# A change to a kernel

A Trainium2 kernel in Tile. Each change is traced through the code before it is run; then its result is given, and at the end why.

## The inputs

From the reference program:

~~~python
D_MODEL = 1024
BATCH = 1
SEQ = 512
DEPTH = 2
N_A_LAYERS = DEPTH // 2
N_B_LAYERS = DEPTH - N_A_LAYERS
SSM_GROUP = 16
SSM_GROUPS = D_MODEL // SSM_GROUP
SSM_STATE = 64
DT_MIN = 1e-3
DT_MAX = 1e-1
HEAD_DIM = 64
N_HEADS = D_MODEL // HEAD_DIM
DILATED_BRANCHES = ((128, 1), (512, 4), (2048, 16))
N_BRANCHES = len(DILATED_BRANCHES)
BRANCH_WIDTH = N_HEADS * HEAD_DIM
Q_WIDTH = N_BRANCHES * BRANCH_WIDTH
D_FF = 4 * D_MODEL
BLOCK = 128
EPS = 1e-6
NEG = -1e30
kernel_name = "yoco_s5_dilated_attn_hybrid"
_drawn_inputs = setup_inputs
def setup_inputs(seed: int = 0) -> dict:
    key = jax.random.key(seed)
    ks = jax.random.split(key, 24)
    f32 = jnp.float32
    def nrm(k, shape, std):
        return jax.random.normal(k, shape, f32) * std
    n_idx = jnp.arange(SSM_STATE, dtype=f32)
    gp = (N_A_LAYERS, SSM_GROUPS, SSM_STATE)
    return {
        "x": nrm(ks[0], (BATCH, SEQ, D_MODEL), 1.0),
        "c": nrm(ks[1], (BATCH, D_MODEL), 1.0),
        "ln_g": 1.0 + nrm(ks[2], (DEPTH, 2, D_MODEL), 0.02),
        "ada_w": nrm(ks[3], (DEPTH, 2, D_MODEL, 3 * D_MODEL), 0.5 * D_MODEL ** -0.5),
        "ada_b": nrm(ks[4], (DEPTH, 2, 3 * D_MODEL), 0.02),
        "ssm_lam_re": -0.5 + nrm(ks[5], gp, 0.01),
        "ssm_lam_im": math.pi * n_idx + nrm(ks[6], gp, 0.01),
        "ssm_log_dt": jax.random.uniform(ks[7], (N_A_LAYERS, SSM_GROUPS), f32, math.log(DT_MIN), math.log(DT_MAX)),
        "ssm_b_re": nrm(ks[8], gp + (SSM_GROUP,), (2 * SSM_GROUP) ** -0.5),
        "ssm_b_im": nrm(ks[9], gp + (SSM_GROUP,), (2 * SSM_GROUP) ** -0.5),
        "ssm_c_re": nrm(ks[10], (N_A_LAYERS, SSM_GROUPS, SSM_GROUP, SSM_STATE), 0.5),
        "ssm_c_im": nrm(ks[11], (N_A_LAYERS, SSM_GROUPS, SSM_GROUP, SSM_STATE), 0.5),
        "ssm_d": nrm(ks[12], (N_A_LAYERS, D_MODEL), 1.0),
        "ssm_w_glu": nrm(ks[13], (N_A_LAYERS, D_MODEL, 2 * D_MODEL), D_MODEL ** -0.5),
        "kv_g": 1.0 + nrm(ks[14], (D_MODEL,), 0.02),
        "kv_ada_w": nrm(ks[15], (D_MODEL, 2 * D_MODEL), 0.5 * D_MODEL ** -0.5),
        "kv_ada_b": nrm(ks[16], (2 * D_MODEL,), 0.02),
        "w_kv": nrm(ks[17], (D_MODEL, 2 * Q_WIDTH), D_MODEL ** -0.5),
        "attn_w_q": nrm(ks[18], (N_B_LAYERS, D_MODEL, Q_WIDTH), D_MODEL ** -0.5),
        "attn_w_o": nrm(ks[19], (N_B_LAYERS, BRANCH_WIDTH, D_MODEL), BRANCH_WIDTH ** -0.5),
        "mlp_w1": nrm(ks[20], (DEPTH, D_MODEL, D_FF), D_MODEL ** -0.5),
        "mlp_w2": nrm(ks[21], (DEPTH, D_FF, D_MODEL), D_FF ** -0.5),
        "final_g": 1.0 + nrm(ks[22], (D_MODEL,), 0.02),
    }
def setup_inputs(seed=0):
    import zlib
    import numpy as np
    out = dict(_drawn_inputs(seed))
    spreads = {}
    factors = {'ln_g': 4.254, 'ssm_lam_re': 8.0, 'kv_g': 8.0, 'kv_ada_b': 8.0, 'final_g': 2.835}
    for name, (base, spread) in spreads.items():
        noise = np.random.default_rng([zlib.crc32(name.encode()), seed]).standard_normal(out[name].shape)
        drawn = base * np.exp(spread * noise) if base else spread * noise
        out[name] = __import__('jax').numpy.asarray(drawn.astype(out[name].dtype))
    for name, factor in factors.items():
        out[name] = (out[name] * factor).astype(out[name].dtype)
    return out
~~~

## The kernel

This version passes the check below. Parts that the changes do not touch are left out, as marked.

~~~python
import math
from contextlib import ExitStack
import concourse.bass as bass
import concourse.tile as tile
from concourse import mybir
from concourse._compat import with_exitstack
F32 = mybir.dt.float32
F32R = mybir.dt.float32r
AF = mybir.ActivationFunctionType
ALU = mybir.AluOpType
P = 128
D = 1024
KT = D // P
T = 512
FF = 4 * D
L = 8
NC = T // L
GI = 32
EPS = 1e-6
MAGIC = 1.5 * 2.0 ** 23
TWO_PI_1 = 6.28125
TWO_PI_2 = 0.0019350051879882812
TWO_PI_3 = 2.0 * math.pi - TWO_PI_1 - TWO_PI_2
NEG = -1e30
C_ID = 0
C_ONE = 128
# ... lines 27 to 33 stand in the diff
    c = np.zeros((P, C_N), np.float32)
    i = np.arange(P)
    c[i, C_ID + i] = 1.0
    c[:, C_ONE:C_ONE + P] = 1.0
    c[i, C_SWAP + i] = 1.0
    c[i, C_SWAP + (i + 64) % P] = 1.0
    c[:, C_SG] = np.where(i < 64, -1.0, 1.0)
    c[:, C_SG + 1] = -c[:, C_SG]
    for e in range(2):
# ... lines 43 to 48 stand in the diff
    for qb in range(4):
        n = 32 * (qb + 1)
        jq = (qb * 32 + ii)[:, None]
        jk = np.arange(n)[None]
        m2 = jk <= jq
        m3 = m2 & ((jq - jk) % 4 == 0)
        dist = (4 * ii + r)[:, None] - np.arange(P)[None]
        parts = [m2, m3, dist >= 0] + ([dist + P <= P] if qb else [])
        ms.append(np.where(np.concatenate(parts, 1), 0.0, NEG).astype(np.float32))
    return {"cst": c, "msk": np.concatenate(ms, 1)}
class Trunk:
# ... lines 60 to 66 left out
    def t(self, shape, tag, bufs=1, dt=F32):
        self.n += 1
        return self.sb.tile(shape, dt, name=f"{tag}_{self.n}", tag=tag, bufs=bufs)
    def w(self, shape, dt=F32):
        return self.t(shape, "W", 13, dt)
    def hid(self, shape, dt=F32):
        return self.t(shape, "hid", 4, dt)
    def mm_ps(self):
        self.n += 1
        return self.ps.tile([P, 512], F32, name=f"mm{self.n}", tag="mm", bufs=4)
    def aux_ps(self):
        self.n += 1
        return self.ps.tile([P, 512], F32, name=f"aux{self.n}", tag="aux", bufs=4)
    def setup(self):
        nc, a = self.nc, self.a
        self.cst = self.t([P, C_N], "cst")
        nc.sync.dma_start(self.cst, a["cst"])
        self.ident = self.cst[:, C_ID:C_ID + P]
        self.ones = self.cst[:, C_ONE:C_ONE + P]
        self.swap = self.cst[:, C_SWAP:C_SWAP + P]
        self.eps = self.t([P, 1], "eps")
        nc.vector.memset(self.eps, EPS)
        crow = self.t([KT, P], "crow")
        nc.sync.dma_start(crow, a["c"][0].rearrange("(k p) -> k p", p=P))
        pt = self.aux_ps()
        nc.tensor.transpose(pt[:, 0:KT], crow, self.ident[0:KT, 0:KT])
        ex = self.t([P, KT], "cex")
        nc.scalar.activation(ex, pt[:, 0:KT], AF.Exp, scale=-1.0)
        nc.vector.tensor_scalar(ex, ex, 1.0, None, ALU.add)
        nc.vector.reciprocal(ex, ex)
        self.cs = self.t([P, KT], "cs")
        nc.vector.tensor_tensor(self.cs, pt[:, 0:KT], ex, ALU.mult)
    def vectors(self):
        nc, a = self.nc, self.a
        self.vec = {}
        rows = [("ln_g", a["ln_g"].rearrange("l n (k p) -> (l n k) p", p=P), 32),
                ("kv_g", a["kv_g"].rearrange("(k p) -> k p", p=P), 8),
                ("final_g", a["final_g"].rearrange("(k p) -> k p", p=P), 8),
                ("kv_b", a["kv_ada_b"].rearrange("(k p) -> k p", p=P), 16),
                ("ada_b", a["ada_b"].rearrange("l n (k p) -> (l n k) p", p=P), 96)]
        groups = [rows[:4], rows[4:]]
        for gi, grp in enumerate(groups):
            n = sum(r[2] for r in grp)
            nat = self.t([n, P], f"vnat{gi}")
            o = 0
            for _, ap, m in grp:
                nc.sync.dma_start(nat[o:o + m], ap)
                o += m
            pt = self.aux_ps()
            nc.tensor.transpose(pt[:, 0:n], nat, self.ident[0:n, 0:n])
            col = self.t([P, n], f"vcol{gi}")
            nc.vector.tensor_copy(col, pt[:, 0:n])
            o = 0
            for name, _, m in grp:
                self.vec[name] = col[:, o:o + m]
                o += m
    def load_x(self):
        nc, a = self.nc, self.a
        xn = [self.hid([P, 4, 512]) for _ in range(2)]
        xv = a["x"][0].rearrange("(c i l) (s f) -> i s c l f", i=2, l=4, s=2)
        for i in range(2):
            for s in range(2):
                nc.sync.dma_start(xn[i][s * 64:(s + 1) * 64], xv[i, s])
        self.x_nat = xn
        self.h = [self.t([P, T], f"h{k}") for k in range(KT)]
# ... lines 132 to 145 stand in the diff
            nc.scalar.activation(junk, xn[l // 4][:, l % 4], AF.Square, accum_out=ss[:, l:l + 1])
        pt = self.aux_ps()
        nc.tensor.matmul(pt[:, 0:L], self.swap, ss, start=True, stop=True)
# ... lines 149 to 206 stand in the diff
        eng.tensor_tensor(outr, outr, tmp, ALU.subtract)
        eng.tensor_tensor(outi, ar, bi, ALU.mult)
        eng.tensor_tensor(tmp, ai, br, ALU.mult)
        eng.tensor_tensor(outi, outi, tmp, ALU.add)
    def ssm_params(self):
        nc, a = self.nc, self.a
        v = nc.vector
        G = 64
        ld = self.t([G, 1], "ld")
        nc.sync.dma_start(ld, a["ssm_log_dt"][0].unsqueeze(1))
        lam = self.t([G, 2, G], "lam")
# ... lines 218 to 235 stand in the diff
        (LR, LI, CS, SN, R8, CR, CI) = [q[:, i] for i in range(7)]
        x = qx[0:G, 14:24]
        (RD, TH, X0, X1, X2, X3, RR, C0, S0, X4) = [x[:, i] for i in range(10)]
        def two(y):
            return y.unsqueeze(1).broadcast_to([G, 2, G])
        v.tensor_scalar(RD, lre, ld, None, ALU.mult)
        v.tensor_scalar(TH, lim, ld, None, ALU.mult)
        nc.scalar.activation(RR, RD, AF.Exp)
        nc.scalar.activation(R8, two(RD), AF.Exp, scale=float(L))
        v.tensor_scalar(X0, TH, 1.0 / (2.0 * math.pi), MAGIC, ALU.mult, ALU.add)
        v.tensor_scalar(X0, X0, -MAGIC, None, ALU.add)
        for cst in (TWO_PI_1, TWO_PI_2, TWO_PI_3):
            v.scalar_tensor_tensor(TH, X0, -cst, TH, ALU.mult, ALU.add)
        v.tensor_scalar(TH, TH, 3.1415925, -3.1415925, ALU.min, ALU.max)
        nc.scalar.activation(X1, TH, AF.Sin, scale=0.5)
# ... lines 251 to 253 left out
        v.tensor_tensor(X2, X2, X3, ALU.add)
        v.reciprocal(X2, X2)
        v.tensor_tensor(X1, X1, X1, ALU.mult)
        v.tensor_scalar(C0, X1, -2.0, 1.0, ALU.mult, ALU.add)
# ... lines 258 to 262 left out
        v.tensor_scalar(X0, l1, -1.0, None, ALU.add)
        v.tensor_tensor(X1, X0, lre, ALU.mult)
        v.tensor_tensor(X3, l2, lim, ALU.mult)
        v.tensor_tensor(X1, X1, X3, ALU.add)
        v.tensor_tensor(CR, two(X1), two(X2), ALU.mult)
        v.tensor_tensor(X1, l2, lre, ALU.mult)
        v.tensor_tensor(X3, X0, lim, ALU.mult)
        v.tensor_tensor(X1, X1, X3, ALU.subtract)
        v.tensor_tensor(CI, two(X1), two(X2), ALU.mult)
        pt = self.aux_ps().rearrange("p (i g) -> p i g", g=G)
        for i in range(7):
            nc.tensor.transpose(pt[:, i], q[:, i].rearrange("g s n -> g (s n)"), self.ident[0:G, 0:G])
        pw = self.w([P, 4, 8, G])
        pwr, pwi, pcr, pci = [pw[:, i] for i in range(4)]
# ... lines 277 to 284 stand in the diff
            v.tensor_copy(rq[rows], pt[rows, 2:5, s * GI:(s + 1) * GI])
        n = 1
        while n < 8:
            br = pwr[:, n - 1:n].broadcast_to([P, n, G])
# ... lines 289 to 333 stand in the diff
        et = ew[:, 0:32].rearrange("p x g -> p (x g)").rearrange("p (g x) -> p g x", g=GI)
        src = (rq[:, 0], rq[:, 1])
        for j in range(3):
            self.cmul(eng, sq[:, j, 0], sq[:, j, 1], src[0], src[1], src[0], src[1], et[:, :, j])
            src = (sq[:, j, 0], sq[:, j, 1])
        eng.memset(er[:, :, 0], 1.0)
        eng.memset(ei[:, :, 0], 0.0)
        eng.tensor_copy(er[:, :, 1], src[0])
        eng.tensor_copy(ei[:, :, 1], src[1])
        n = 1
        while n < NC - 1:
            m = min(n, NC - 1 - n)
            br = er[:, :, n:n + 1].broadcast_to([P, GI, m])
            bi = ei[:, :, n:n + 1].broadcast_to([P, GI, m])
            self.cmul(eng, er[:, :, n + 1:n + m + 1], ei[:, :, n + 1:n + m + 1],
# ... lines 349 to 398 stand in the diff
                for q_ in range(4):
                    g = j * 4 + q_
                    o = pk[q_ * 32:(q_ + 1) * 32, j]
                    if i == 0:
                        nc.tensor.matmul(o, bz[:, g, 16:48], q[:, g, 0:8].rearrange("p l c -> p (l c)"),
                                         start=True, stop=False)
                    elif i == 1:
                        nc.tensor.matmul(o[:, 16:], bz[:, g, 0:32], q[:, g, 0:7].rearrange("p l c -> p (l c)"),
                                         start=False, stop=False)
# ... lines 408 to 414 stand in the diff
            if z0:
# ... lines 416 to 430 stand in the diff
            for gi in range(8):
                for s in range(2):
                    nc.tensor.matmul(d[s * 64:(s + 1) * 64, gi], pT[:, s * 8 + gi, i * 64:(i + 1) * 64],
# ... lines 434 to 441 stand in the diff
        v.tensor_tensor(zr, zr, tm, ALU.add)
        v.tensor_tensor(zi, di, er, ALU.mult)
        v.tensor_tensor(tm, dr, ei, ALU.mult)
        v.tensor_tensor(zi, zi, tm, ALU.subtract)
# ... lines 446 to 467 stand in the diff
                gi = hb * 4 + jj
                for s in range(2):
                    g = s * 8 + gi
                    nc.tensor.matmul(py[s * 64:(s + 1) * 64, jj], ut[:, gi, s * 64:(s + 1) * 64],
# ... lines 472 to 481 stand in the diff
            pt = self.aux_ps().rearrange("p (r s c) -> p r s c", r=4, s=2)
            for r in range(4):
                nc.tensor.transpose(pt[:, r], y[:, hb * 4 + r].rearrange("p g c -> p (g c)"), self.ident)
            for s in range(2):
                zv = z[s].rearrange("p (c l) -> p l c", l=L)
                nc.scalar.activation(zv[:, hb * 4:hb * 4 + 4], pt[:, :, s, :], AF.Gelu_apprx_tanh)
        uz = self.t([P, 4, T], f"uz{ft}", dt=F32R)
        for s in range(2):
            uh, ul = uz[:, 2 * s], uz[:, 2 * s + 1]
            nc.scalar.copy(uh, z[s])
            nc.vector.tensor_tensor(ul, z[s], uh.bitcast(F32), ALU.subtract)
            self.z[ft + 4 * s] = (uh, ul)
    def weights(self, aps):
        nc = self.nc
        raw = self.w([P, KT, 256])
# ... lines 497 to 501 left out
        wh = self.w([P, KT, 256], F32R)
        wl = self.w([P, KT, 256], F32R)
        nc.scalar.copy(wh, raw)
        nc.vector.tensor_tensor(wl, raw, wh.bitcast(F32), ALU.subtract)
        return wh, wl
    def linear(self, w, u, outs, order=range(KT)):
        nc = self.nc
        wh, wl = w
        for i, o in enumerate(outs):
            cs = slice(i * P, (i + 1) * P)
            for k in order:
                uh, ul = u[k]
                nc.tensor.matmul(o, wh[:, k, cs], uh, start=(k == order[0]), stop=False)
                nc.tensor.matmul(o, wh[:, k, cs], ul, start=False, stop=False)
                nc.tensor.matmul(o, wl[:, k, cs], uh, start=False, stop=(k == order[-1]))
# ... lines 517 to 519 left out
    def h_add(self, k, src, gate, stats):
        nc = self.nc
        nc.vector.scalar_tensor_tensor(self.h[k], src, gate[:, k:k + 1], self.h[k], ALU.mult, ALU.add)
        if stats:
            self.square(k)
    def square(self, k):
# ... lines 526 to 529 left out
        else:
            t = self.t([P, T], "sg", 2)
            nc.scalar.activation(t, self.h[k], AF.Square)
            nc.vector.tensor_tensor(self.sq, self.sq, t, ALU.add)
    def glu(self, gate):
        nc = self.nc
        w = self.a["ssm_w_glu"][0]
        u = [self.z[k] for k in range(KT)]
        for ob in range(KT):
            wt = self.weights([w[:, ob * P:(ob + 1) * P], w[:, D + ob * P:D + (ob + 1) * P]])
            pv, pg = self.mm_ps(), self.mm_ps()
            self.linear(wt, u, [pv, pg], (0, 4, 1, 5, 2, 6, 3, 7))
            sg = self.t([P, T], "sg", 2)
            nc.scalar.activation(sg, pg, AF.Sigmoid)
            nc.vector.tensor_tensor(sg, pv, sg, ALU.mult)
            self.h_add(ob, sg, gate, True)
            self.side(2)
    def rstd(self):
        nc = self.nc
        pt = self.mm_ps()
        nc.tensor.matmul(pt, self.ones, self.sq, start=True, stop=True)
        r = self.t([P, T], "rstd")
        nc.scalar.activation(r, pt, AF.Sqrt, bias=self.eps, scale=1.0 / D)
        nc.vector.reciprocal(r, r)
        return r
    def gain(self, g, scale, tag):
        o = self.t([P, KT], tag)
        self.nc.vector.scalar_tensor_tensor(o, scale, 1.0, g, ALU.add, ALU.mult)
        return o
    def modulate(self, r, g, shift, uh, ul):
        nc = self.nc
        for k in range(KT):
            t = self.t([P, T], "sg", 2)
# ... lines 563 to 566 left out
    def u_tiles(self):
        uz = [self.t([P, 4, T], f"uz{k}", dt=F32R) for k in range(4)]
        return [uz[k % 4][:, k // 4 * 2] for k in range(KT)], [uz[k % 4][:, k // 4 * 2 + 1] for k in range(KT)]
    def mlp(self, layer, r, ada):
        nc = self.nc
        a = self.a
        lng = self.vec["ln_g"][:, (layer * 2 + 1) * 8:(layer * 2 + 2) * 8]
# ... lines 574 to 577 left out
        for q in range(4):
            hh = [self.hid([P, 4, T], F32R) for _ in range(2)]
            hl = [self.hid([P, 4, T], F32R) for _ in range(2)]
            for c in range(4):
                c0 = q * D + c * 256
                wt = self.weights([w1[:, c0:c0 + 256]])
# ... lines 584 to 595 left out
            for c in range(4):
                wt = self.weights([w2[q * D:(q + 1) * D, c * 256:c * 256 + 256]])
# ... lines 598 to 604 left out
        self.msk = self.t([P, sum(M_W)], "msk", dt=mybir.dt.bfloat16)
# ... lines 606 to 608 left out
    def attn_unit(self, qb, hd, kq, v, po, pt_sb):
# ... lines 610 to 621 left out
        for b in (1, 2):
# ... lines 623 to 625 left out
            for r in range(4):
                nc.tensor.matmul(ps[r * 32:(r + 1) * 32, (b - 1) * n:b * n], qv[rows, r, qb * 32:(qb + 1) * 32],
                                 kv_[rows, r, 0:n], start=True, stop=True,
                                 tile_position=(hd % 2 * 64, r * 32))
        o = sum(M_W[:qb])
        st = self.t([P, 4], "st", 4)
# ... lines 632 to 638 left out
        pp = self.aux_ps().rearrange("p (i x) -> p i x", i=4)
# ... lines 640 to 643 left out
        pt = pt_sb.rearrange("p (i x) -> p i x", i=4)
# ... lines 645 to 658 left out
    def attention(self, r, adaq, adakv):
        nc, a = self.nc, self.a
        gq = self.gain(self.vec["ln_g"][:, 16:24], adaq[:, 8:16], "gq")
# ... lines 662 to 672 left out
        def proj_v(quad):
            v = []
            for b in range(3):
                wt = self.weights([wk[:, 3 * D + b * D + quad * 256:3 * D + b * D + quad * 256 + 256]])
# ... lines 677 to 680 left out
                for half in range(2):
                    ps = self.mm_ps().rearrange("p (t n) -> p t n", t=2)
                    for j in range(2):
                        tb = half * 2 + j
# ... lines 685 to 696 left out
        def proj_kq(pair):
            ta = self.w([P, 4, T])
            tb_ = self.w([P, 4, T])
            kq = [(ta[:, 0], ta[:, 1]), (ta[:, 2], ta[:, 3]), (tb_[:, 0], tb_[:, 1])]
            for b in range(3):
                c0 = b * D + pair * P
                wt = self.weights([wk[:, c0:c0 + P], wq[:, c0:c0 + P]])
                pk, pq = self.mm_ps(), self.mm_ps()
                self.linear((wt[0][:, :, 0:P], wt[1][:, :, 0:P]), ukv, [pk])
                self.linear((wt[0][:, :, P:], wt[1][:, :, P:]), uq, [pq])
                nc.scalar.copy(kq[b][0], pk)
# ... lines 708 to 713 left out
        def attn(pair, kq, pts, v):
            po = self.aux_ps()
            i = 0
            for qb in range(4):
                for hd in (2 * pair, 2 * pair + 1):
                    self.attn_unit(qb, hd, kq, v, po, pts[i % 2])
                    i += 1
            o = self.t([P, T], f"h{pair}")
            nc.vector.tensor_copy(o.rearrange("p (b i r) -> p b r i", b=4, r=4),
                                  po.rearrange("p (b r i) -> p b r i", b=4, r=4))
# ... lines 724 to 726 left out
        for pair in range(KT):
# ... lines 728 to 735 left out
        for k in range(KT):
            nc.scalar.copy(oh[k], ow[k])
            nc.vector.tensor_tensor(ol[k], ow[k], oh[k].bitcast(F32), ALU.subtract)
        uo = list(zip(oh, ol))
        self.h = [self.t([P, T], f"h{k}") for k in range(KT)]
        for k in range(KT):
            nc.sync.dma_start(self.h[k], hs[k])
        for c in range(4):
            wt = self.weights([wo[:, c * 256:c * 256 + 256]])
            ps = [self.mm_ps(), self.mm_ps()]
            self.linear(wt, uo, ps)
            for j in range(2):
                self.h_add(c * 2 + j, ps[j], adaq[:, 16:24], True)
    def final(self, r):
        nc = self.nc
        g = self.vec["final_g"]
        f = []
        for k in range(KT):
            if k % 4 == 0:
                ft = self.w([P, 4, T])
            t = ft[:, k % 4]
            nc.vector.scalar_tensor_tensor(t, self.h[k], g[:, k:k + 1], r, ALU.mult, ALU.mult)
            f.append(t)
        for tb in range(4):
            o = self.w([P, D])
            for hf in range(2):
                pt = self.aux_ps().rearrange("p (k x) -> p k x", k=4)
                for k in range(4):
                    nc.tensor.transpose(pt[:, k], f[hf * 4 + k][:, tb * P:(tb + 1) * P], self.ident)
                cp = nc.scalar.copy if hf else nc.vector.tensor_copy
                cp(o[:, hf * 512:(hf + 1) * 512], pt.rearrange("p k x -> p (k x)"))
            nc.sync.dma_start(self.out[0, tb * P:(tb + 1) * P], o)
    def ada_jobs(self, w, ncols, b, tag):
        nc = self.nc
        o = self.t([P, ncols // P], tag)
        def job(c0):
            raw = self.w([P, KT, 256])
            nc.sync.dma_start(raw, w[:, c0:c0 + 256].rearrange("(k p) n -> p k n", p=P))
            acc = self.t([P, 256], "aacc", 2)
            nc.vector.tensor_scalar(acc, raw[:, 0], self.cs[:, 0:1], None, ALU.mult)
            for k in range(1, KT):
                nc.vector.scalar_tensor_tensor(acc, raw[:, k], self.cs[:, k:k + 1], acc, ALU.mult, ALU.add)
            pa = self.aux_ps()
            for j in range(2):
                nc.tensor.matmul(pa[:, j:j + 1], acc[:, j * P:(j + 1) * P], self.ones[:, 0:1], start=True, stop=True)
            k0 = c0 // P
            nc.vector.tensor_tensor(o[:, k0:k0 + 2], pa[:, 0:2], b[:, k0:k0 + 2], ALU.add)
        for c0 in range(0, ncols, 256):
            self.jobs.append(lambda c0=c0: job(c0))
        return o
    def run(self):
        nc, a = self.nc, self.a
# ... lines 788 to 813 stand in the diff
            return
        self.side(len(self.jobs))
        adaq = self.ada_jobs(a["ada_w"][1, 0], 3 * D, ab[:, 48:72], "ada10")
        adakv = self.ada_jobs(a["kv_ada_w"], 2 * D, self.vec["kv_b"], "adakv")
        ada11 = self.ada_jobs(a["ada_w"][1, 1], 3 * D, ab[:, 72:96], "ada11")
        self.mlp(0, self.rstd(), ada01)
        if stop == "h2":
            return
        self.side(len(self.jobs))
        self.masks()
        self.attention(self.rstd(), adaq, adakv)
        if stop == "h3":
            return
        self.mlp(1, self.rstd(), ada11)
        if stop == "h4":
            return
        self.final(self.rstd())
# ... lines 831 to 833 left out
_INS = ["x", "c", "ln_g", "ada_w", "ada_b", "ssm_lam_re", "ssm_lam_im", "ssm_log_dt", "ssm_b_re", "ssm_b_im",
        "ssm_c_re", "ssm_c_im", "ssm_d", "ssm_w_glu", "kv_g", "kv_ada_w", "kv_ada_b", "w_kv",
        "attn_w_q", "attn_w_o", "mlp_w1", "mlp_w2", "final_g"]
def kernel(**inputs):
# ... lines 838 to 851 left out
    out = nc.dram_tensor("out_0_dram", (1, T, D), F32, kind="ExternalOutput").ap()
# ... lines 853 to 856 left out
~~~

## The check

Each version is built for the chip and then run in the instruction-level simulator with its race detector on. The run must end, and the outputs must be finite and agree with the reference within bounds. A version can fail by a data race, a semaphore race, a deadlock, NaN or inf, wrong values, a read of memory that it has not written, or a refusal by the build. The simulator fills memory that was never written with NaN and refuses most reads of bytes that still belong to an earlier tile. Tile gives a tile its slot at its first write; tiles of one tag take their slots in the order in which the code first writes them, while other ready work may be reordered; a deadlock over slots is found when the kernel is built. The race detector takes semaphore waits and drains, with what follows from them, as order. Queue order serves between TensorE's matmuls and transposes, except in the row-tile case below; on another engine it does not order a compute instruction's write after an earlier compute instruction's read, whatever the distance. It also counts as data races, when nothing orders them, two engines on one PSUM bank and 32-partition quadrant, reads included; two matmuls from different row tiles of one tiling mode into one bank and quadrant; and two Pool instructions in which different Q7 cores both read or both write the same 16 partitions, the cores being counted from each operand's start partition. A wait on an engine's compute instruction covers its earlier compute instructions. Most reads of SBUF or PSUM bytes last written under another tensor's name are refused, padding included.

## Change 1, to the kernel above

~~~diff
--- before.py
+++ after.py
@@ -27,7 +27,10 @@
 C_SWAP = 256
 C_DK = 384
 C_SG = 416
-C_N = 418
+C_REP = 418
+C_MSK = 546
+C_BLK = 562
+C_N = 566
 M_W = [64 * (qb + 1) + (256 if qb else 128) for qb in range(4)]
 def _constants():
     import numpy as np
@@ -43,6 +46,11 @@
         for ch in range(16):
             w = e
             c[e * 16 + ch, C_DK + w * 16 + ch] = 1.0
+    for j in range(4):
+        for r in range(16):
+            c[32 * j + r, C_REP + r:C_REP + P:16] = 1.0
+    c[i, C_MSK + i % 16] = 1.0
+    c[i, C_BLK + i // 32] = 1.0
     q = np.arange(P)
     r, ii = q // 32, q % 32
     ms = []
@@ -132,14 +140,6 @@
     def norm_x(self):
         nc = self.nc
         xn = self.x_nat
-        for ft in range(4):
-            for hb in range(2):
-                pt = self.aux_ps().rearrange("p (r s c) -> p r s c", r=4, s=2)
-                for r in range(4):
-                    nc.tensor.transpose(pt[:, r], xn[hb][:, r, ft * P:(ft + 1) * P], self.ident)
-                for s in range(2):
-                    hv = self.h[ft + 4 * s].rearrange("p (c l) -> p l c", l=L)
-                    nc.scalar.copy(hv[:, hb * 4:hb * 4 + 4], pt[:, :, s, :])
         ss = self.t([P, L], "ss")
         junk = self.t([P, 512], "sqs")
         for l in range(L):
@@ -149,58 +149,78 @@
         rs = self.t([P, L], "rs")
         nc.scalar.activation(rs, pt[:, 0:L], AF.Sqrt, bias=self.eps, scale=1.0 / D)
         nc.vector.reciprocal(rs, rs)
-        for l in range(L):
-            xl = xn[l // 4][:, l % 4]
-            nc.scalar.activation(xl, xl, AF.Identity, scale=rs[:, l:l + 1])
-    def ada_bcast(self):
+        self.xg = []
+        for hf in range(2):
+            xg = self.w([P, 16, L, 16])
+            for l in range(L):
+                nc.scalar.activation(xg[:, :, l], xn[l // 4][:, l % 4, hf * 256:(hf + 1) * 256]
+                                     .rearrange("p (g c) -> p g c", c=16), AF.Identity, scale=rs[:, l:l + 1])
+            self.xg.append(xg)
+    def transpose_x(self, ft):
+        nc = self.nc
+        for hb in range(2):
+            pt = self.mm_ps().rearrange("p (r s c) -> p r s c", r=4, s=2)
+            for r in range(4):
+                nc.tensor.transpose(pt[:, r], self.x_nat[hb][:, r, ft * P:(ft + 1) * P], self.ident)
+            for s in range(2):
+                hv = self.h[ft + 4 * s].rearrange("p (c l) -> p l c", l=L)
+                nc.scalar.copy(hv[:, hb * 4:hb * 4 + 4], pt[:, :, s, :])
+    def spread_vectors(self):
+        nc = self.nc
+        m = self.t([P, 3, KT], "ada0")
+        nc.vector.tensor_copy(m[:, 0:2].rearrange("p i k -> p (i k)"), self.vec["ada_b"][:, 0:16])
+        nc.vector.tensor_copy(m[:, 2], self.vec["ln_g"][:, 0:8])
+        po = self.aux_ps()
+        for j in range(8):
+            nc.tensor.matmul(po[0:32, j * 24:(j + 1) * 24], self.cst[:, C_ID + j * 16:C_ID + (j + 2) * 16],
+                             m.rearrange("p i k -> p (i k)"), start=True, stop=True)
+        self.spread = self.t([32, 3, 8, 8], "spread")
+        nc.vector.tensor_copy(self.spread.rearrange("p i k j -> p j i k"),
+                              po[0:32, 0:192].rearrange("p (j i k) -> p j i k", j=8, i=3))
+    def ada_first(self):
         nc, a = self.nc, self.a
-        cb = self.t([P, KT, 64], "cb")
-        nc.vector.tensor_copy(cb, self.cs.unsqueeze(2).broadcast_to([P, KT, 64]))
-        srcs = [a["ada_b"][0, 0, 0:D], a["ada_b"][0, 0, D:2 * D], a["ln_g"][0, 0]]
+        cb = self.t([P, KT, 32], "cb")
+        nc.vector.tensor_copy(cb, self.cs.unsqueeze(2).broadcast_to([P, KT, 32]))
         w = a["ada_w"][0, 0].rearrange("(k p) n -> k p n", p=P)
-        psh, psc = self.mm_ps(), self.mm_ps()
+        pa = self.aux_ps()
         for k in range(KT):
-            wt = self.t([P, 2, 2, 512], f"uz{k % 4}")
-            nc.sync.dma_start(wt.rearrange("p i s n -> p (i s n)"), w[k, :, 0:2 * D])
-            for i, o in enumerate((psh, psc)):
-                for s in range(2):
-                    nc.tensor.matmul(o[s * 64:(s + 1) * 64], cb[:, k, :], wt[:, i, s],
-                                     start=(k == 0), stop=(k == KT - 1))
-        bb = self.gq
-        for i, s_ in enumerate(srcs[:2]):
-            for s in range(2):
-                ap = s_[s * 512:(s + 1) * 512].unsqueeze(0).broadcast_to([64, 512])
-                nc.sync.dma_start(bb[s * 64:(s + 1) * 64, i], ap)
-        sh, g = bb[:, 0], bb[:, 1]
-        lg = self.t([P, 512], "sg", 2)
-        for s in range(2):
-            ap = srcs[2][s * 512:(s + 1) * 512].unsqueeze(0).broadcast_to([64, 512])
-            nc.sync.dma_start(lg[s * 64:(s + 1) * 64], ap)
-        nc.vector.tensor_tensor(sh, psh, sh, ALU.add)
-        nc.vector.scalar_tensor_tensor(g, psc, 1.0, g, ALU.add, ALU.add)
-        nc.vector.tensor_tensor(g, g, lg, ALU.mult)
-        self.mod = (sh, g)
+            wt = self.w([P, 4, 512]) if k % 3 == 2 else self.t([P, 4, 512], f"uz{k % 3 * 3}")
+            nc.sync.dma_start(wt.rearrange("p i n -> p (i n)"), w[k, :, 0:2 * D])
+            for i in range(4):
+                nc.tensor.matmul(pa[i * 32:(i + 1) * 32], cb[:, k], wt[:, i], start=(k == 0), stop=(k == KT - 1),
+                                 tile_position=(0, i * 32))
+        msk = self.cst[:, C_MSK:C_MSK + 16].unsqueeze(1).broadcast_to([P, GI, 16])
+        sel = self.t([P, GI, 16], "sg", 2)
+        nc.vector.tensor_tensor(sel, pa.rearrange("p (g c) -> p g c", c=16), msk, ALU.mult)
+        red = self.t([P, GI], "red")
+        nc.vector.tensor_reduce(red, sel, mybir.AxisListType.X, ALU.add)
+        rep = self.cst[:, C_REP:C_REP + P]
+        sp = self.spread.rearrange("p i k j -> p (i k j)")
+        pm = self.aux_ps()
+        nc.tensor.matmul(pm[:, 0:192], rep[0:32], sp, start=True, stop=False)
+        blk = self.cst[:, C_BLK:C_BLK + 4].unsqueeze(2).broadcast_to([P, 4, GI])
+        rb = self.t([P, 4, GI], "redb")
+        nc.vector.tensor_tensor(rb, red.unsqueeze(1).broadcast_to([P, 4, GI]), blk, ALU.mult)
+        nc.tensor.matmul(pm[:, 0:P], rep, rb.rearrange("p i g -> p (i g)"), start=False, stop=True)
+        self.mod = self.t([P, 2, 64], "mod")
+        nc.vector.tensor_copy(self.mod[:, 0], pm[:, 0:64])
+        lng = self.t([P, 64], "lng0")
+        nc.vector.tensor_copy(lng, pm[:, 128:192])
+        nc.vector.scalar_tensor_tensor(self.mod[:, 1], pm[:, 64:128], 1.0, lng, ALU.add, ALU.mult)
     def ssm_in(self, ft):
         nc = self.nc
-        fs = slice(ft * P, (ft + 1) * P)
-        sh, g = self.mod[0][:, fs], self.mod[1][:, fs]
-        uu = self.w([P, 2, 8, P])
-        un = uu[:, 0].rearrange("p g (l c) -> p g l c", c=16)
-        for i, xt in enumerate(self.x_nat):
-            xs = xt[:, :, fs]
-            nc.vector.tensor_tensor(xs, xs, g.unsqueeze(1).broadcast_to([P, 4, P]), ALU.mult)
-            nc.vector.tensor_tensor(un[:, :, i * 4:i * 4 + 4].rearrange("p g l c -> p l g c"),
-                                    xs.rearrange("p l (g c) -> p l g c", c=16),
-                                    sh.rearrange("p (g c) -> p g c", c=16).unsqueeze(1).broadcast_to([P, 4, 8, 16]),
-                                    ALU.add)
-        ut = uu[:, 1]
+        ut = self.unit[ft]["uu"][:, 0]
+        xg = self.xg[ft // 2]
         for hb in range(2):
             pt = self.mm_ps().rearrange("p (g x) -> p g x", g=4)
             for j in range(4):
-                gi = hb * 4 + j
-                nc.tensor.transpose(pt[:, j], un[:, gi].rearrange("p l c -> p (l c)"), self.ident)
-            nc.scalar.copy(ut[:, hb * 4:hb * 4 + 4], pt)
-        return ut, uu[:, 0].rearrange("p g x -> p (g x)")
+                g = ft % 2 * 8 + hb * 4 + j
+                nc.tensor.transpose(pt[:, j], xg[:, g].rearrange("p l c -> p (l c)"), self.ident)
+            sh, g = [self.mod[:, i].rearrange("p (s f g) -> p f g s", s=2, f=4)[:, ft, hb * 4:hb * 4 + 4]
+                     .unsqueeze(3).broadcast_to([P, 4, 2, NC]) for i in range(2)]
+            uv = ut[:, hb * 4:hb * 4 + 4].rearrange("p g (s c) -> p g s c", s=2)
+            nc.vector.tensor_tensor(uv, pt.rearrange("p g (s c) -> p g s c", s=2), g, ALU.mult)
+            nc.vector.tensor_tensor(uv, uv, sh, ALU.add)
     def cmul(self, eng, outr, outi, ar, ai, br, bi, tmp):
         eng.tensor_tensor(outr, ar, br, ALU.mult)
         eng.tensor_tensor(tmp, ai, bi, ALU.mult)
@@ -218,18 +238,16 @@
         nc.sync.dma_start(lam[:, 0], a["ssm_lam_re"][0])
         nc.sync.dma_start(lam[:, 1], a["ssm_lam_im"][0])
         lre, lim = lam[:, 0], lam[:, 1]
-        bn = [self.t([G, 2, 1024], f"uz{i}") for i in range(2)]
-        cn = [self.t([G, 16, 2, G], f"uz{i + 2}") for i in range(2)]
-        for j in range(2):
-            for i, nm in enumerate(("re", "im")):
-                nc.sync.dma_start(bn[j][:, i ^ j], a["ssm_b_" + nm][0].rearrange("g n c -> g (n c)"))
-        for j in range(2):
-            for i, nm in enumerate(("re", "im")):
-                nc.sync.dma_start(cn[j][:, :, i ^ j], a["ssm_c_" + nm][0])
+        bn = self.t([G, 2, 1024], "uz1")
+        cn = self.t([G, 16, 2, G], "uz2")
+        for i, nm in enumerate(("re", "im")):
+            nc.sync.dma_start(bn[:, i], a["ssm_b_" + nm][0].rearrange("g n c -> g (n c)"))
+        for i, nm in enumerate(("re", "im")):
+            nc.sync.dma_start(cn[:, :, i], a["ssm_c_" + nm][0])
+        self.load_x()
         dn = self.t([G, 2, 16], "dn")
         for e in range(2):
             nc.sync.dma_start(dn[:, e], a["ssm_d"][0].rearrange("(g c) -> g c", c=16))
-        self.load_x()
         nc.scalar.activation(ld, ld, AF.Exp)
         qx = self.w([P, 32, G])
         q = qx[0:G, 0:14].rearrange("p (i j) n -> p i j n", j=2)
@@ -277,8 +295,10 @@
         tmp = qx[:, 24:28]
         v.tensor_copy(pwr[:, 0], pt[:, 0])
         v.tensor_copy(pwi[:, 0], pt[:, 1])
-        v.tensor_copy(pcr[:, 7], pt[:, 5])
-        v.tensor_copy(pci[:, 7], pt[:, 6])
+        pc0 = self.t([P, 2, G], "pc0")
+        v.tensor_copy(pc0[:, 0], pt[:, 5])
+        v.tensor_copy(pc0[:, 1], pt[:, 6])
+        self.cmul(v, pcr[:, 7], pci[:, 7], pc0[:, 0], pc0[:, 1], pwr[:, 0], pwi[:, 0], tmp[:, 0])
         rq = self.t([P, 3, GI], "rq")
         for s in range(2):
             rows = slice(s * 64, s * 64 + 64)
@@ -289,45 +309,41 @@
             bi = pwi[:, n - 1:n].broadcast_to([P, n, G])
             lo, hi = slice(8 - 2 * n, 8 - n), slice(8 - n, 8)
             self.cmul(v, pcr[:, lo], pci[:, lo], pcr[:, hi], pci[:, hi], br, bi, tmp[:, 0:n])
-            self.cmul(v, pwr[:, n:2 * n], pwi[:, n:2 * n], pwr[:, 0:n], pwi[:, 0:n], br, bi, tmp[:, 0:n])
+            m = min(n, 7 - n)
+            self.cmul(v, pwr[:, n:n + m], pwi[:, n:n + m], pwr[:, 0:m], pwi[:, 0:m], br[:, 0:m], bi[:, 0:m],
+                      tmp[:, 0:m])
             n *= 2
-        self.pw = (pwr, pwi, pcr, pci)
+        self.pw = (pwr, pwi, pcr, pci, pc0[:, 0], pc0[:, 1])
         bc = [self.w([P, 2, G, 16]) for _ in range(2)]
         self.bT, self.cT = bc
-        sg = self.cst[:, C_SG:C_SG + 2]
-        for nat, o, isb in ((bn, bc[0], True), (cn, bc[1], False)):
-            for j in range(2):
-                vw = nat[j].rearrange("g i (n c) -> g c (i n)", c=16) if isb else \
-                    nat[j].rearrange("g c i n -> g c (i n)")
-                for hb in range(2):
-                    pt = self.aux_ps().rearrange("p (c g) -> p c g", g=G)
-                    for ch in range(8):
-                        nc.tensor.transpose(pt[:, ch], vw[:, hb * 8 + ch], self.ident[0:G, 0:G])
+        for vw, o, sgn in ((bn.rearrange("g i (n c) -> g c (i n)", c=16), bc[0], ((1, 1), (-1, 1))),
+                           (cn.rearrange("g c i n -> g c (i n)"), bc[1], ((1, -1), (1, 1)))):
+            for hb in range(2):
+                pt = self.aux_ps().rearrange("p (c g) -> p c g", g=G)
+                for ch in range(8):
+                    nc.tensor.transpose(pt[:, ch], vw[:, hb * 8 + ch], self.ident[0:G, 0:G])
+                pv = pt.rearrange("p c g -> p g c")
+                for j in range(2):
                     ov = o[:, j, :, hb * 8:hb * 8 + 8]
-                    pv = pt.rearrange("p c g -> p g c")
-                    if isb and j == 1:
-                        nc.scalar.activation(ov, pv, AF.Identity, scale=sg[:, 0:1])
-                    elif not isb and j == 0:
-                        nc.scalar.activation(ov, pv, AF.Identity, scale=sg[:, 1:2])
-                    else:
+                    if j == 0 and sgn[j] == (1, 1):
                         nc.scalar.copy(ov, pv)
-        self.gq = self.w([P, 4, 512])
-        self.q8 = self.gq[:, 2:4].rearrange("p i n -> p (i n)").rearrange("p (g c) -> p g c", c=16)
-        ew = self.w([P, 64, GI])
-        t8 = [ew[:, 32 + 16 * i:48 + 16 * i].rearrange("p x g -> p (x g)").rearrange("p (g c) -> p g c", c=16)
-              for i in range(2)]
-        for i in range(2):
-            g8 = slice(i * 32, i * 32 + 32)
-            v.tensor_tensor(self.q8[:, g8], pwr[:, 7, g8].unsqueeze(2).broadcast_to([P, 32, 16]),
-                            self.cT[:, 0, g8], ALU.mult)
-            v.tensor_tensor(t8[i], pwi[:, 7, g8].unsqueeze(2).broadcast_to([P, 32, 16]),
-                            self.cT[:, 1, g8], ALU.mult)
-            v.tensor_tensor(self.q8[:, g8], self.q8[:, g8], t8[i], ALU.subtract)
+                        continue
+                    for i in range(2):
+                        od, pd = ov[i * 64:i * 64 + 64], pv[(i ^ j) * 64:(i ^ j) * 64 + 64]
+                        if sgn[j][i] == 1:
+                            nc.scalar.copy(od, pd)
+                        else:
+                            nc.scalar.mul(od, pd, -1.0)
         pt = self.aux_ps()
         nc.tensor.transpose(pt[0:32, 0:G], dn.rearrange("g e c -> g (e c)"), self.ident[0:G, 0:G])
         self.dT = self.t([32, G], "dT")
         v.tensor_copy(self.dT, pt[0:32, 0:G])
-        eng = nc.vector
+        self.rq = rq
+        self.r8 = rq[:, 2]
+    def ssm_rot(self):
+        eng = self.nc.vector
+        rq = self.rq
+        ew = self.w([P, 40, GI])
         er = self.hid([P, GI, NC])
         ei = self.hid([P, GI, NC])
         sq = ew[:, 32:40].rearrange("p (j i) g -> p j i g", i=2)
@@ -349,50 +365,62 @@
                       er[:, :, 1:m + 1], ei[:, :, 1:m + 1], br, bi, et[:, :, 0:m])
             n += m
         self.rot = (er, ei)
-        self.r8 = rq[:, 2]
-    def ssm_tables(self, ft, peng, qeng):
-        nc = self.nc
-        v = nc.vector
-        pwr, pwi, pcr, pci = self.pw
-        def pw4(x, s, n):
-            g = s * GI + ft * 8
-            return x[:, 0:n, g:g + 8].rearrange("p l g -> p g l").unsqueeze(3).broadcast_to([P, 8, n, 16])
-        def ch4(x, i, s, n):
-            g = s * GI + ft * 8
-            return x[:, i, g:g + 8].unsqueeze(2).broadcast_to([P, 8, n, 16])
+    def pw4(self, i, ft, s, n):
+        g = s * GI + ft * 8
+        return self.pw[i][:, 0:n, g:g + 8].rearrange("p l g -> p g l").unsqueeze(3).broadcast_to([P, 8, n, 16])
+    def ch4(self, x, i, ft, s, n):
+        g = s * GI + ft * 8
+        return x[:, i, g:g + 8].unsqueeze(2).broadcast_to([P, 8, n, 16])
+    def ssm_p(self, ft, engs):
+        nc = self.nc
+        u = self.unit[ft] = {}
         pp = self.w([P, 16, 8, 16])
-        tp = self.w([P, 16, 8, 16])
-        for s in range(2):
+        pT = u["pT"] = self.w([P, 16, P])
+        u["zs"] = self.w([P, 4, 8, NC])
+        u["uu"] = self.w([P, 2, 8, P])
+        for s, eng in enumerate(engs):
             g8 = slice(s * 8, s * 8 + 8)
-            peng.tensor_tensor(pp[:, g8], pw4(pcr, s, 8), ch4(self.bT, 0, s, 8), ALU.mult)
-            peng.tensor_tensor(tp[:, g8], pw4(pci, s, 8), ch4(self.bT, 1, s, 8), ALU.mult)
-            peng.tensor_tensor(pp[:, g8], pp[:, g8], tp[:, g8], ALU.add)
-        tw = self.w([P, 2048])
-        bz = tw[:, 1024:1792].rearrange("p (g x) -> p g x", g=16)
-        nc.vector.memset(bz[:, :, 0:16], 0.0)
-        nc.vector.memset(bz[:, :, 32:48], 0.0)
-        nc.scalar.copy(bz[:, :, 16:32], pp[:, :, 7])
-        q = self.w([P, 16, 8, 16])
-        tq = tw[:, 0:896].rearrange("p (g l c) -> p g l c", g=8, c=16)
-        for s in range(2):
-            g8 = slice(s * 8, s * 8 + 8)
-            qs = q[:, g8, 1:8]
-            qeng.tensor_tensor(qs, pw4(pwr, s, 7), ch4(self.cT, 0, s, 7), ALU.mult)
-            qeng.tensor_tensor(tq, pw4(pwi, s, 7), ch4(self.cT, 1, s, 7), ALU.mult)
-            qeng.tensor_tensor(qs, qs, tq, ALU.subtract)
-        dk = self.t([32, 16, 32], "rstd")
-        for s in range(2):
-            g = s * GI + ft * 8
-            g8 = slice(s * 8, s * 8 + 8)
-            nc.scalar.copy(q[:, g8, 0], self.cT[:, 0, g:g + 8])
-            qeng.tensor_tensor(dk[:, g8], self.dT[:, g:g + 8].unsqueeze(2).broadcast_to([32, 8, 32]),
-                               self.cst[0:32, C_DK:C_DK + 32].unsqueeze(1).broadcast_to([32, 8, 32]), ALU.mult)
-        pT = self.w([P, 16, P])
+            tp = u["zs"][:, 2 * s:2 * s + 2].rearrange("p i g c -> p (i g c)").rearrange("p (g l c) -> p g l c", g=8, c=16)
+            eng.tensor_tensor(pp[:, g8], self.pw4(2, ft, s, 8), self.ch4(self.bT, 0, ft, s, 8), ALU.mult)
+            eng.tensor_tensor(tp, self.pw4(3, ft, s, 8), self.ch4(self.bT, 1, ft, s, 8), ALU.mult)
+            eng.tensor_tensor(pp[:, g8], pp[:, g8], tp, ALU.add)
         for hb in range(4):
             pt = self.aux_ps().rearrange("p (g x) -> p g x", g=4)
             for j in range(4):
                 nc.tensor.transpose(pt[:, j], pp[:, hb * 4 + j].rearrange("p l c -> p (l c)"), self.ident)
             nc.scalar.copy(pT[:, hb * 4:hb * 4 + 4], pt)
+    def ssm_q(self, ft, eng):
+        nc = self.nc
+        u = self.unit[ft]
+        bz = u["bz"] = self.t([P, 16, 48], "msk")
+        eng.memset(bz[:, :, 0:16], 0.0)
+        eng.memset(bz[:, :, 32:48], 0.0)
+        q = u["q"] = self.t([P, 16, 8, 16], f"uz{ft + 1}") if ft < 3 else self.w([P, 16, 8, 16])
+        fl = u["uu"][:, 1].rearrange("p g x -> p (g x)")
+        for s in range(2):
+            g = s * GI + ft * 8
+            g8 = slice(s * 8, s * 8 + 8)
+            b8 = bz[:, g8, 16:32]
+            tb = fl[:, 896:1024].rearrange("p (g c) -> p g c", c=16)
+            c0 = [self.pw[4 + i][:, g:g + 8].unsqueeze(2).broadcast_to([P, 8, 16]) for i in range(2)]
+            eng.tensor_tensor(b8, c0[0], self.bT[:, 0, g:g + 8], ALU.mult)
+            eng.tensor_tensor(tb, c0[1], self.bT[:, 1, g:g + 8], ALU.mult)
+            eng.tensor_tensor(b8, b8, tb, ALU.add)
+            nc.scalar.copy(q[:, g8, 0], self.cT[:, 0, g:g + 8])
+            qs = q[:, g8, 1:8]
+            tq = fl[:, 0:896].rearrange("p (g l c) -> p g l c", g=8, c=16)
+            eng.tensor_tensor(qs, self.pw4(0, ft, s, 7), self.ch4(self.cT, 0, ft, s, 7), ALU.mult)
+            eng.tensor_tensor(tq, self.pw4(1, ft, s, 7), self.ch4(self.cT, 1, ft, s, 7), ALU.mult)
+            eng.tensor_tensor(qs, qs, tq, ALU.subtract)
+        dk = u["dk"] = self.t([32, 16, 32], "rstd")
+        for s in range(2):
+            g = s * GI + ft * 8
+            eng.tensor_tensor(dk[:, s * 8:s * 8 + 8], self.dT[:, g:g + 8].unsqueeze(2).broadcast_to([32, 8, 32]),
+                              self.cst[0:32, C_DK:C_DK + 32].unsqueeze(1).broadcast_to([32, 8, 32]), ALU.mult)
+    def ssm_k(self, ft):
+        nc = self.nc
+        u = self.unit[ft]
+        bz, q, dk = u["bz"], u["q"], u["dk"]
         pk = self.aux_ps().rearrange("p (j x) -> p j x", j=4)
         for j in range(4):
             for i in range(3):
@@ -408,7 +436,7 @@
                     else:
                         nc.tensor.matmul(o[:, 0:32], self.ident[0:32, 0:32], dk[:, g],
                                          start=False, stop=True, tile_position=(0, q_ * 32))
-        mt = self.w([P, 4, 4, P])
+        mt = u["mt"] = self.w([P, 4, 4, P])
         for a_ in range(4):
             z0 = 2 * a_ * 16
             ar = slice(a_ * 32, (a_ + 1) * 32)
@@ -416,15 +444,16 @@
                 nc.gpsimd.memset(mt[ar, :, :, 0:z0], 0.0)
             for q_ in range(4):
                 nc.scalar.copy(mt[ar, q_, :, z0:], pk[q_ * 32:(q_ + 1) * 32, :, 0:P - z0])
-        return q, pT, mt
-    def ssm_scan(self, ft, ut, pT):
+    def ssm_scan(self, ft, eng):
         nc = self.nc
         v = nc.vector
+        u = self.unit[ft]
+        ut, pT = u["uu"][:, 0], u["pT"]
         gs = slice(ft * 8, ft * 8 + 8)
         er, ei = [x[:, gs] for x in self.rot]
         rt = self.t([P, 8, NC], "sqs")
-        nc.gpsimd.memset(rt[:, :, 0], 0.0)
-        nc.gpsimd.tensor_copy(rt[:, :, 1:], self.r8[:, gs].unsqueeze(2).broadcast_to([P, 8, NC - 1]))
+        nc.scalar.copy(rt, self.r8[:, gs].unsqueeze(2).broadcast_to([P, 8, NC]))
+        v.memset(rt[:, :, 0], 0.0)
         pd = []
         for i in range(2):
             d = self.mm_ps().rearrange("p (g c) -> p g c", g=8)
@@ -434,8 +463,7 @@
                                      ut[:, gi, s * 64:(s + 1) * 64], start=True, stop=True)
             pd.append(d)
         dr, di = pd
-        zs = self.w([P, 4, 8, NC])
-        zr, zi, wr, wi = [zs[:, i] for i in range(4)]
+        zr, zi, wr, wi = [u["zs"][:, i] for i in range(4)]
         tm = self.t([P, 8, NC], "sg", 2)
         v.tensor_tensor(zr, dr, er, ALU.mult)
         v.tensor_tensor(tm, di, ei, ALU.mult)
@@ -446,22 +474,23 @@
         fl = "p g c -> p (g c)"
         for z, w in ((zr, wr), (zi, wi)):
             v.tensor_tensor_scan(w.rearrange(fl), rt.rearrange(fl), z.rearrange(fl), 0.0, ALU.mult, ALU.add)
-        S = zs[:, 0:2].rearrange("p i g c -> p (i g c)").rearrange("p (g s c) -> p g s c", s=2, c=NC)
-        nc.gpsimd.memset(S[:, :, :, 0], 0.0)
+        S = u["S"] = u["zs"][:, 0:2].rearrange("p i g c -> p (i g c)").rearrange("p (g s c) -> p g s c", s=2, c=NC)
+        v.memset(S[:, :, :, 0], 0.0)
         n = NC - 1
         wr, wi, er, ei = [x[:, :, 0:n] for x in (wr, wi, er, ei)]
-        ta = self.t([P, 8, NC], "sg", 2)[:, :, 0:n]
-        tb = tm[:, :, 0:n]
         for i, (a1, b1, op) in enumerate(((er, ei, ALU.subtract), (ei, er, ALU.add))):
-            v.tensor_tensor(ta, wr, a1, ALU.mult)
-            v.tensor_tensor(tb, wi, b1, ALU.mult)
+            ta = self.t([P, 8, NC], "sg", 2)[:, :, 0:n]
+            tb = self.t([P, 8, NC], "sg", 2)[:, :, 0:n]
+            eng.tensor_tensor(ta, wr, a1, ALU.mult)
+            eng.tensor_tensor(tb, wi, b1, ALU.mult)
             for s in range(2):
                 rows = slice(s * 64, s * 64 + 64)
                 v.tensor_tensor(S[i * 64:i * 64 + 64, :, s, 1:], ta[rows], tb[rows], op)
-        return S
-    def ssm_out(self, ft, ut, q, mt, S, y):
-        nc = self.nc
-        y = y.rearrange("p (l g c) -> p l g c", l=L, c=16)
+    def ssm_out(self, ft):
+        nc = self.nc
+        u = self.unit[ft]
+        ut, S, q, mt = u["uu"][:, 0], u["S"], u["q"], u["mt"]
+        y = u["zs"][:, 2:4].rearrange("p i g c -> p (i g c)").rearrange("p (l g c) -> p l g c", l=L, c=16)
         for hb in range(2):
             py = self.aux_ps().rearrange("p (g x) -> p g x", g=4)
             for jj in range(4):
@@ -472,10 +501,8 @@
                                      mt[:, g % 4, g // 4], start=True, stop=False)
                 for s in range(2):
                     g = s * 8 + gi
-                    o = py[s * 64:(s + 1) * 64, jj]
-                    nc.tensor.matmul(o[:, 0:112], S[:, gi, s], q[:, g, 1:8].rearrange("p l c -> p (l c)"),
-                                     start=False, stop=False)
-                    nc.tensor.matmul(o[:, 112:], S[:, gi, s], self.q8[:, s * GI + ft * 8 + gi], start=False, stop=True)
+                    nc.tensor.matmul(py[s * 64:(s + 1) * 64, jj], S[:, gi, s],
+                                     q[:, g].rearrange("p l c -> p (l c)"), start=False, stop=True)
             nc.scalar.copy(y[:, :, hb * 4:hb * 4 + 4], py.rearrange("p g (l c) -> p l g c", l=L))
         z = [self.t([P, T], "sg", 2) for _ in range(2)]
         for hb in range(2):
@@ -788,26 +815,46 @@
         stop = getattr(self, "stop", None)
         self.jobs = []
         self.setup()
+        self.z = [None] * KT
+        self.unit = [None] * 4
+        pool, dve = nc.gpsimd, nc.vector
         self.ssm_params()
+        self.vectors()
         self.norm_x()
-        self.vectors()
+        self.spread_vectors()
         ab = self.vec["ada_b"]
+        self.ada_first()
+        self.ssm_p(0, (dve, pool))
+        self.ssm_rot()
+        self.ssm_q(0, pool)
+        self.transpose_x(0)
+        self.transpose_x(1)
+        self.ssm_in(0)
+        self.ssm_scan(0, dve)
+        self.ssm_p(1, (dve, dve))
+        self.ssm_k(0)
+        self.ssm_q(1, pool)
+        self.ssm_in(1)
+        self.ssm_scan(1, dve)
+        self.ssm_p(2, (dve, dve))
+        self.ssm_out(0)
+        self.ssm_k(1)
+        self.ssm_q(2, pool)
+        self.transpose_x(2)
+        self.transpose_x(3)
+        self.ssm_in(2)
+        self.ssm_scan(2, dve)
+        self.ssm_p(3, (dve, dve))
+        self.ssm_out(1)
+        self.ssm_k(2)
+        self.ssm_q(3, pool)
+        self.ssm_in(3)
+        self.ssm_scan(3, dve)
+        self.ssm_out(2)
+        self.ssm_k(3)
+        self.ssm_out(3)
         gate = self.ada_jobs(a["ada_w"][0, 0][:, 2 * D:], D, ab[:, 16:24], "ada00")
         ada01 = self.ada_jobs(a["ada_w"][0, 1], 3 * D, ab[:, 24:48], "ada01")
-        self.ada_bcast()
-        self.z = [None] * KT
-        pool, dve = nc.gpsimd, nc.vector
-        tb, io, st = [None] * 4, [None] * 4, [None] * 4
-        tb[0] = self.ssm_tables(0, dve, dve)
-        tb[1] = self.ssm_tables(1, pool, pool)
-        for ft in range(4):
-            io[ft] = self.ssm_in(ft)
-            st[ft] = self.ssm_scan(ft, io[ft][0], tb[ft][1])
-            if ft:
-                self.ssm_out(ft - 1, io[ft - 1][0], tb[ft - 1][0], tb[ft - 1][2], st[ft - 1], io[ft - 1][1])
-            if 0 < ft < 3:
-                tb[ft + 1] = self.ssm_tables(ft + 1, pool, pool)
-        self.ssm_out(3, io[3][0], tb[3][0], tb[3][2], st[3], io[3][1])
         self.side(4)
         self.glu(gate)
         if stop == "h1":
~~~

### Trace

1. Hunks in order.
- Constants: `C_REP`, `C_MSK`, `C_BLK` added, `C_N` 418 → 566; three fills.
- `norm_x`: h transposes leave; scaled x goes into two W tiles `xg`.
- New `transpose_x` (mm PSUM, `h{k}`), `spread_vectors` (`ada0`, `spread`), `ada_first` (`cb`, uz0, uz3, W, `sg`, `red`, `redb`, `mod`, `lng0`); `ssm_in` rewritten.
- `ssm_params`: one `bn`, one `cn`, `pc0`, shifted powers, `q8` removed.
- `ssm_rot`, `ssm_p`, `ssm_q`, `ssm_k` are split out; `bz` in tag `msk`, `q` in uz tags.
- `ssm_scan`, `ssm_out` read `self.unit`; `run` reordered.

2. Constants. REP takes columns 418..545, MSK 546..561, BLK 562..565, which ends at 566. `c[32 * j + r, C_REP + r:C_REP + P:16]` gives one row per r < 16 in each 32-row block; rows 16..31 of a block stay zero.

3. `spread_vectors`: does the slice for j = 7 leave the identity? Columns 112..143 take 16 columns of `C_ONE`, so `po[16:32]` for j = 7 holds column sums. They are finite, and `rep[0:32]` multiplies rows 16..31 by zero. Rows 0..15 hold d = k·128 + j·16 + r, and `"p i k j"` puts group k·8+j at that column. The 8 `start=True` matmuls use disjoint columns and only clear bits, so earlier data survives.

4. `ada_first`, the matmuls: for each k, four matmuls go to `pa[i*32:(i+1)*32]`, K = 128, M = 32, N = 512, one bank. Does one `start=(k == 0)` clear another's sum? The Trainium skill's PSUM page gives a zero region as bank × written quadrants; each i owns one quadrant, so the sums stand apart.

5. `ada_first`, the selection: `sel` keeps c = p % 16, `red[p, g]` is block p//32, group g. `rb` keeps block i only on its own rows. The matmul by `rep` gives `pm[p, i*32+g]` from row 32i + p%16. i = 0,1 are shift, i = 2,3 scale: 64 columns each, matching `pm[:, 0:64]` and `pm[:, 64:128]`. The first matmul set the bits over 0:192, so `start=False` on 0:128 adds. K = 32 then K = 128 into one bank are row tiles of different modes, not two tiles of one mode. `scalar_tensor_tensor` takes one PSUM input, with `lng` in SBUF: legal.

6. `ssm_in`: `xg[hf][:, g, l, c]` holds features hf·256 + g·16 + c; g = ft%2·8 + hb·4 + j lies in 0..15. After transpose the partition is l·16+c, agreeing with p%16 of `mod`. The view `(s f g)` with s=2, f=4 has group s·32+ft·8+g, shape [128,4,2,64] on both sides. Gain is read from index 1, shift from 0. `transpose_x` reads `x_nat`, which nothing now scales in place, so h receives raw x.

7. `ssm_params`, signs. Old b, j=1: (−im, +re); new `(-1, 1)` with `(i ^ j)` gives −pv[64:], +pv[0:64]. Old c, j=0: (re, −im); new `(1, -1)` gives the same; j=1: (im, re). They agree.

8. Powers. `m = min(n, 7 - n)` runs 1, 2, 3, filling pwr 0..6; readers ask `pw4(0, ft, s, 7)`. pwr[:,7] stays unwritten: who reads it? `q8` is gone and `pwr[:, n-1:n]` stops at index 3, so nobody. `pcr[7]` is now pc0·λ, so pT carries λ^(8−l), the state carries one extra λ, and `ssm_out` uses q[l] = cT·λ^l for l = 0..7, where λ^(l+1) stood before. The scan is linear, so the product is unchanged. `bz`, formerly pp[:,:,7], is rebuilt from unshifted `pc0`.

9. W, 13 slots. Before `ssm_p(0)`: pw, bT, cT, xg0, xg1 = 5. Then zs0, pT0, uu0 = 8. `ssm_p(1)` adds pp1, zs1, pT1; scan(0) frees pT0; `ssm_k(0)` and `ssm_q(1)` add mt0, uu1; at most 13 even with pT0 and pp1 alive. After `ssm_scan(1)` xg0 and pT1 go: 9; `ssm_p(2)` peaks at 12. `ssm_out(0)` returns uu0, zs0, mt0: 8. A second round peaks at 12, and q3 in W gives 11 after `ssm_out(1)`. Every release precedes its need in code order, so no cycle.

10. Other tags. uz1: bn → q0 → z of ft 1; q0's last reader is `ssm_out(0)`, and uz1 is rewritten in `ssm_out(1)`. uz2 and uz3 follow likewise. `msk`: bz is 16·48·4 = 3072 B, the mask 1536·2 = 3072 B; bz0 is read by `ssm_k(0)` before `ssm_q(1)`. `sg`: tm is finished before ta, tb take both slots. hid: x_nat (2), er, ei = 4.

11. Aliases inside zs: tp uses planes 0..1 and 2..3, `S` takes 0..1 after the scans read zr, zi, and `y` takes 2..3 after wr, wi are read. Each overlap is within one tile, where every access pair is tracked. `rt` is copied whole before `v.memset(rt[:, :, 0], 0.0)`, so the scan reads no unwritten byte.

12. Pool. `ssm_q` on Pool works from partition 0 throughout, dk included. The mt memsets start at 32, 64, 96, so other cores write those bytes than a former tenant's. Are they ordered? A former uu or pp was last read by TensorE, which waited on later Pool work (q, or pp itself); a wait covers Pool's earlier instructions. The step finds the order after that former tenant's writes through TensorE.

13. Space: W 106496, hid 32768, uz 32768, h 16384, sg 4096, rstd 2048, sqs 2048, msk 3072 = 199680. cst 2272, eps/cex/cs/crow 608, vnat and vcol 1664, ss/rs 64, ld/lam/dn/dT/rq 1312, cb 1024, aacc 2048, ada tags 384, gains and st about 224: 209280. New pc0 512, ada0 96, spread 768, red 128, redb 512, mod 512, lng0 256 = 2784: about 212064 against about 208 KiB. Net growth is 2784 + 576 − 1024 = 2336. The tags on omitted lines, such as `self.sq`'s, cannot be read; if it shares `sqs` the total fits by about 700 B. No printed line exceeds the limit.

14. `ssm_out`: the mt matmul starts the 128 columns of `py[.., jj]`; the single S matmul adds over the same 128. `ssm_k(ft)` precedes `ssm_out(ft)` for every ft, so mt, q and S exist. `self.z` and `self.unit` are set before use.

15. Weighing. No value error, missing write or unordered pair was found. The riskiest new access is the Pool scratch and mt slot reuse, which TensorE's reads in `ssm_k` and `ssm_out` close only for a former tenant's bytes; the remaining doubt is the thin SBUF margin with unprinted tags. The forecast is a pass, a build refusal for space being the next likeliest.

Verdict before the run: it passes the check (chance of passing: 74 in 100).

### Result

The version passed the check.

## Why change 1 passed

A near version failed with a data race:

~~~text
PsumBankConflict: PSUM bank conflict (core 0): PE WRITE(aux62_370) and the earlier PE WRITE(aux62_370) both use PSUM bank 0, partitions 0-31, and nothing orders them: the earlier instruction is PE instruction #151 and engine PE is only synchronized with PE instructions through #133. PSUM collision: two Tensor Engine matmuls from different row tiles (stationary operands at SBUF partitions 0 and 32, tiling mode 32x128) write the same PSUM bank quadrant (partitions 0-127 and 0-127) without ordering. The PE array runs different row tiles of one tiling mode concurrently; on trn2 this is NRT error 1004 (PSUM_COLLISION) at 4 or more fp32 columns per matmul and silently wrong sums at 1-2 columns.
[cut]
~~~

From that version to this one:

~~~diff
--- before.py
+++ after.py
@@ -30,5 +30,6 @@
 C_REP = 418
 C_MSK = 546
-C_N = 562
+C_BLK = 562
+C_N = 566
 M_W = [64 * (qb + 1) + (256 if qb else 128) for qb in range(4)]
 def _constants():
@@ -50,4 +51,5 @@
             c[32 * j + r, C_REP + r:C_REP + P:16] = 1.0
     c[i, C_MSK + i % 16] = 1.0
+    c[i, C_BLK + i // 32] = 1.0
     q = np.arange(P)
     r, ii = q // 32, q % 32
@@ -197,8 +199,8 @@
         pm = self.aux_ps()
         nc.tensor.matmul(pm[:, 0:192], rep[0:32], sp, start=True, stop=False)
-        for i in range(4):
-            r = slice(i * 32, i * 32 + 32)
-            nc.tensor.matmul(pm[:, i * 32:(i + 1) * 32], rep[r], red[r], start=False, stop=(i == 3),
-                             tile_position=(i * 32, 0))
+        blk = self.cst[:, C_BLK:C_BLK + 4].unsqueeze(2).broadcast_to([P, 4, GI])
+        rb = self.t([P, 4, GI], "redb")
+        nc.vector.tensor_tensor(rb, red.unsqueeze(1).broadcast_to([P, 4, GI]), blk, ALU.mult)
+        nc.tensor.matmul(pm[:, 0:P], rep, rb.rearrange("p i g -> p (i g)"), start=False, stop=True)
         self.mod = self.t([P, 2, 64], "mod")
         nc.vector.tensor_copy(self.mod[:, 0], pm[:, 0:64])
~~~

The weakest place is the bank `pm` in `ada_first`. Its first write is `nc.tensor.matmul(pm[:, 0:192], rep[0:32], sp, start=True, stop=False)`, with a 32-row stationary operand.

The near version then added four matmuls with `rep[r]`, `red[r]` and `tile_position=(i * 32, 0)`. Those are four row tiles, and each output spans partitions 0-127 of the same bank. Its message names stationary partitions 0 and 32, mode 32x128, PE instruction #151, with PE synchronized only through #133. The tile `aux62_370` is likely `pm`. The partition-0 partner may be i = 0 or the `rep[0:32]` matmul; the message does not say which.

This version spreads `red` over four masked copies, `red.unsqueeze(1)` times `blk`, so that row block i feeds only columns 32i..32i+31. One matmul with K = 128, `nc.tensor.matmul(pm[:, 0:P], rep, rb...)`, then does the work of the four. It fills all row groups, so beside the `rep[0:32]` matmul it is not another row tile of one mode.

The deciding rule is in the message and the skill's PSUM page: different row tiles may not write one bank at the same time, and software must order them. The words "of one tiling mode" also stand in both. The simulator pass does not show how a chip runs it: not run.

The trace in hindsight. Step 5 decided it: "K = 32 then K = 128 into one bank are row tiles of different modes, not two tiles of one mode" closes the hazard that the near version met.

Recounted: W needs at most 13 slots, `pwr` fills indices 0 to 6, M_W sums to 1536, and space comes to about 212,100 of about 212,800 bytes, about 700 spare.

Step 13 rested on left-out lines for the tag of `self.sq`, and on about 224 bytes for gains and `st`. Step 12 left open which former tenant the `mt` slot had. The pass settles that the build finds space and that the race detector accepts the Pool order. Step 15 called the Pool reuse riskiest, though the near run failed at `pm`.

To carry over. When small matmuls add into one PSUM bank from stationary operands at different start partitions, check whether they are row tiles of one tiling mode; folding them into one K = 128 matmul over a block-masked operand leaves no such pair among them.
